# A change to a kernel

A Trainium2 kernel in raw Bass. Each change is traced through the code before it is run; then its result is given, and at the end why.

## The inputs

From the reference program:

~~~python
D_MODEL = 1024
BATCH = 1
SEQ = 512
DEPTH = 1
DEC_BATCH = 8
DEC_SEQ = 8
PAST_LEN = 4096
PAGE_SIZE = 128
N_META = 16
NORM_EPS = 1e-6
CONV_A_DIM = D_MODEL
CONV_A_W = 3
SSD_INNER = 2 * D_MODEL
SSD_HEADDIM = 64
SSD_HEADS = SSD_INNER // SSD_HEADDIM
SSD_STATE = 128
SSD_GROUPS = 4
SSD_HPG = SSD_HEADS // SSD_GROUPS
SSD_CONV_W = 4
SSD_CONV_DIM = SSD_INNER + 2 * SSD_GROUPS * SSD_STATE
SSD_CHUNK = 128
IN_DIM = 3 * CONV_A_DIM + SSD_INNER + SSD_CONV_DIM + SSD_HEADS + 2 * D_MODEL
PEER_HEADS = 8
N_KEYS = 128
N_EXPERTS = N_KEYS * N_KEYS
PEER_TOPK = 16
PEER_QDIM = 256
PEER_HALF = PEER_QDIM // 2
PEER_BLOCK = 256
kernel_name = 'hybrid_shortconv_ssd_peer_step'
_drawn_inputs = setup_inputs
def setup_inputs(seed: int = 0) -> dict:
    key = jax.random.key(seed)
    ks = jax.random.split(key, 32)
    f32 = jnp.float32
    nrm = lambda k, shape, scale: jax.random.normal(k, shape, f32) * scale
    dt_init = jnp.exp(jax.random.uniform(ks[10], (DEPTH, SSD_HEADS), f32, math.log(1e-3), math.log(1e-1)))
    return {
        'x_prompt': nrm(ks[0], (BATCH, SEQ, D_MODEL), 1.0),
        'x_sample': nrm(ks[1], (DEC_BATCH, DEC_SEQ, D_MODEL), 1.0),
        'state_conv_a': nrm(ks[2], (DEPTH, DEC_BATCH, CONV_A_W - 1, CONV_A_DIM), 1.0),
        'state_conv_ssd': nrm(ks[3], (DEPTH, DEC_BATCH, SSD_CONV_W - 1, SSD_CONV_DIM), 1.0),
        'state_ssm': nrm(ks[4], (DEPTH, DEC_BATCH, SSD_HEADS, SSD_HEADDIM, SSD_STATE), 0.1),
        'meta_tokens': nrm(ks[5], (N_META, D_MODEL), 1.0),
        'norm_mix_w': 1.0 + nrm(ks[6], (DEPTH, D_MODEL), 0.02),
        'w_in': nrm(ks[7], (DEPTH, D_MODEL, IN_DIM), D_MODEL ** -0.5),
        'conv_a_w': nrm(ks[8], (DEPTH, CONV_A_W, CONV_A_DIM), CONV_A_W ** -0.5),
        'w_a_out': nrm(ks[9], (DEPTH, CONV_A_DIM, D_MODEL), CONV_A_DIM ** -0.5),
        'ssd_conv_w': nrm(ks[11], (DEPTH, SSD_CONV_W, SSD_CONV_DIM), SSD_CONV_W ** -0.5),
        'ssd_conv_b': nrm(ks[12], (DEPTH, SSD_CONV_DIM), 0.01),
        'ssd_dt_bias': dt_init + jnp.log(-jnp.expm1(-dt_init)),
        'ssd_a_log': jnp.log(jax.random.uniform(ks[13], (DEPTH, SSD_HEADS), f32, 1.0, 16.0)),
        'ssd_d': 1.0 + nrm(ks[14], (DEPTH, SSD_HEADS), 0.1),
        'ssd_norm_w': 1.0 + nrm(ks[15], (DEPTH, SSD_INNER), 0.02),
        'w_ssd_out': nrm(ks[16], (DEPTH, SSD_INNER, D_MODEL), SSD_INNER ** -0.5),
        'w_o': nrm(ks[17], (DEPTH, D_MODEL, D_MODEL), D_MODEL ** -0.5),
        'norm_ffn_w': 1.0 + nrm(ks[18], (DEPTH, D_MODEL), 0.02),
        'peer_w_q': nrm(ks[19], (DEPTH, D_MODEL, PEER_HEADS * PEER_QDIM), D_MODEL ** -0.5),
        'peer_sub_keys': nrm(ks[20], (DEPTH, PEER_HEADS, 2, N_KEYS, PEER_HALF), PEER_HALF ** -0.5),
        'peer_u': nrm(ks[21], (DEPTH, N_EXPERTS, D_MODEL), D_MODEL ** -0.5),
        'peer_v': nrm(ks[22], (DEPTH, N_EXPERTS, D_MODEL), PEER_HEADS ** -0.5),
        'norm_final_w': 1.0 + nrm(ks[23], (D_MODEL,), 0.02),
    }
def setup_inputs(seed=0):
    import zlib
    import numpy as np
    out = dict(_drawn_inputs(seed))
    spreads = {}
    factors = {'ssd_conv_b': 3.666, 'ssd_norm_w': 8.775, 'norm_final_w': 24.361, 'norm_ffn_w': 12.853}
    for name, (base, spread) in spreads.items():
        noise = np.random.default_rng([zlib.crc32(name.encode()), seed]).standard_normal(out[name].shape)
        drawn = base * np.exp(spread * noise) if base else spread * noise
        out[name] = __import__('jax').numpy.asarray(drawn.astype(out[name].dtype))
    for name, factor in factors.items():
        out[name] = (out[name] * factor).astype(out[name].dtype)
    return out
~~~

## The kernel

This version passes the check below. Parts that the changes do not touch are left out, as marked.

~~~python
from contextlib import ExitStack
import concourse.bass as bass
from concourse import mybir
ALU = mybir.AluOpType
ACT = mybir.ActivationFunctionType
AX = mybir.AxisListType
F32 = mybir.dt.float32
F32R = mybir.dt.float32r
BF16 = mybir.dt.bfloat16
U32 = mybir.dt.uint32
P = 128
D = 1024
KT = D // P
N_META, SEQ = 16, 512
DEC_B, DEC_L = 8, 8
TP = N_META + SEQ
TS = DEC_B * DEC_L
T = TP + TS
HF = T // 2
HP = TP - HF
TK = T - N_META
HK = TK // 2
EPS = 1e-6
HEADS, HEADDIM, STATE = 32, 64, 128
GROUPS, HPG = 4, 8
GW = HPG * HEADDIM
XT = 2 * D // P
CT = XT + 2 * GROUPS
HA, HS = 2, 3
LA = HA + TP + DEC_B * (HA + DEC_L)
LS = HS + TP + DEC_B * (HS + DEC_L)
CHUNKS = [(0, N_META)] + [(N_META + P * c, P) for c in range(SEQ // P)] + [(TP, TS)]
NC = len(CHUNKS)
PH, NKEYS, TOPK = 8, 128, 16
# ... lines 35 to 37 left out
TT = [(ND, PH)] + [(t, PH) for t in range(0, ND - HALF, P)] + [(ND - HALF, PH // 2)]
# ... lines 39 to 45 left out
NT = 8
NQ = T // NT
# ... lines 48 to 56 left out
N_PICK = PH * TOPK
# ... lines 58 to 61 left out
assert M_GATE == TAIL
SEARCH = 6 * 2 * PH * (NKEYS + 192) + 6 * PH * (TOPK * TOPK + 192) + 2304 + 2 * 6400
# ... lines 64 to 69 stand in the diff
U_PARK = U_XBC + N_XBC
U_GA = U_PARK + N_PARK - N_PRE
U_AO = U_GA + N_GA
U_SO = U_AO + N_AO
U_WO = U_SO + N_SO
U_WQ = U_WO + N_WO
U_PEER = U_WQ + N_WQ
UNITS = U_PEER + 2 * NKEYS
PARKED = [*range(U_PRE, U_XBC), *range(U_PARK, U_GA)]
L_WO = U_SO + KT
L_SHIFT = U_WO - L_WO
TURN0 = 4
RAW = 4
# ... lines 83 to 100 left out
def gathers_after(m):
# ... lines 102 to 108 stand in the diff
    act_dram = nc.dram_tensor("activation_scratch", [TAIL, P, ND], F32).ap()
    base = ((nc.sbuf_base + 63) // 64) * 64
    end = nc.sbuf_usable_end
    with ExitStack() as ctx:
        def at(name, off, shape, dt=F32):
            n = 4
            for s in shape[1:]:
                n *= s
            assert base + off + n <= end, (name, off + n, end - base)
            return nc.alloc_sbuf_tensor_at(name, shape, dt, offset=base + off)
        def sem(name):
            return ctx.enter_context(nc.semaphore(name))
        TW = 4 * T
        LSB, LAB = ((4 * w + 31) // 32 * 32 for w in (LS, LA))
        def stack(start):
            pos = [start]
            def put(name, shape, dt=F32):
                n = 4
                for s in shape[1:]:
                    n *= s
                r = at(name, pos[0], shape, dt)
                pos[0] += (n + 31) // 32 * 32
                return r
            return put, pos
        const, pos = stack(0)
        ident = const("ident", [P, P])
# ... lines 135 to 138 left out
        iota = const("iota", [P, P])
        ones_r = const("ones", [P, P], F32R)
# ... lines 141 to 147 stand in the diff
        newa = const("newa", [P, KT, 1 + DEC_B, HA])
        news = const("news", [P, CT, 1 + DEC_B, HS])
        R_HT = pos[0]
        R_RING = R_HT + 2 * KT * TW
        R_XS = R_RING + (RAW + 4) * 4 * D
        R1 = R_XS + XT * TW
        R_TMP = R1 + 2 * KT * TW
        R_X = R_TMP + 18400
        R_MA = R_X + KT * TW
        h_hi = at("h_hi", R_HT, [P, KT, T], F32R)
        h_lo = at("h_lo", R_HT + KT * TW, [P, KT, T], F32R)
        m_hi = at("m_hi", R1, [P, KT, TK], F32R)
        m_lo = at("m_lo", R1 + KT * TW, [P, KT, TK], F32R)
        g_hi = at("g_hi", R_HT, [P, KT, TK], F32R)
        g_lo = at("g_lo", R_HT + KT * TW, [P, KT, TK], F32R)
        raw = at("raw", R_RING, [P, RAW, D])
# ... lines 164 to 166 left out
        xs = at("xs", R_XS, [P, XT, T])
        bc = at("bc", R1, [P, 2 * GROUPS, T])
        tmp = [at(f"tmp{i}", R_TMP + i * TW, [P, T]) for i in range(7)]
        sq, hf = tmp[0:2], tmp[2:4]
# ... lines 171 to 189 stand in the diff
        xde = scr("xde", [P, GW])
        ysb = scr("ysb", [P, GW])
# ... lines 192 to 198 left out
        stage = [scr(f"stage{i}", [P, T]) for i in range(2)]
        v_hi = at("v_hi", R1, [P, KT, T], F32R)
        v_lo = at("v_lo", R1 + KT * TW, [P, KT, T], F32R)
        line_a = at("line_a", R_TMP, [P, LA])
        cv_a = at("cv_a", R_TMP + LAB, [P, LA])
# ... lines 204 to 209 stand in the diff
        n_lo = at("n_lo", R_HT, [P, XT, T], F32R)
        sqg = [at(f"sqg{i}", R_HT + (XT - 4 + i) * TW, [P, TK]) for i in range(4)]
# ... lines 212 to 254 left out
        ps = ctx.enter_context(nc.psum_tensor("ps", [P, 8, 512], F32))
        acc = [ps[:, 0:2, 0:HF], ps[:, 2:4, 0:HF]]
        acck = [ps[:, 0:2, 0:HK], ps[:, 2:4, 0:HK]]
        ssp = ps[:, 4:6, 0:HF]
        inv = ps[:, 6:8, 0:HF]
        turned = ps[0:NQ, 7, 400:400 + NT]
# ... lines 261 to 266 left out
        ld = [sem(f"unit_loaded{i}") for i in range(RAW)]
# ... lines 268 to 270 left out
        s_unit = sem("unit_used")
# ... lines 272 to 277 stand in the diff
        s_ac = sem("scalar_chain")
        s_sq = sem("squares_ready")
        s_sqa = sem("squares_added")
        s_ss = sem("squares_summed")
        s_var = sem("mean_squares_ready")
        s_turn = sem("mean_squares_turned")
        s_vt = sem("mean_squares_copied")
        s_std = sem("deviation_ready")
        s_diag = sem("diagonals_ready")
# ... lines 287 to 289 left out
        s_h = sem("normed_split")
        s_cv = sem("conv_done")
        s_xbc = sem("xbc_ready")
        s_sp = sem("dt_for_exp")
        s_spe = sem("dt_exp_done")
# ... lines 295 to 313 left out
        s_parked = [sem("parked0"), sem("parked1")]
# ... lines 315 to 329 left out
        s_q = sem("queries_ready")
# ... lines 331 to 365 left out
        block = ctx.enter_context(nc.Block())
# ... lines 367 to 375 stand in the diff
            tail = line[:, h + TP:].rearrange("p (b r) -> p b r", b=DEC_B)
            return [(a[:, 0, :], line[:, h:h + HF]), (a[:, 1, 0:HP], line[:, h + HF:h + TP]),
# ... lines 378 to 380 left out
        def line_out(cv, h):
            return sample_view(cv[:, h + TP:])[:, :, 0:DEC_L]
        def c_(name, i):
# ... lines 384 to 397 stand in the diff
            with sp_.Fori(1, UNITS // RAW) as i:
                for r in range(RAW):
                    stream(i * RAW + r, r)
            for n in range(UNITS // RAW * RAW, UNITS):
                sp_.wait_ge(s_w, n - RAW + 1)
                sp_.dma_start(raw[:, n % RAW, :], units[n]).then_inc(ld[n % RAW], 16)
# ... lines 404 to 406 left out
            def link(ins):
                chain[0] += 1
                ins.then_inc(s_pc, 1)
                pool.wait_ge(s_pc, chain[0])
# ... lines 411 to 465 left out
        def _(pe):
# ... lines 467 to 482 left out
            def part(n, k0, k1, mov=(h_hi, h_lo), L=None):
                L = n if L is None else L
                if k0 == 0:
                    if L >= 2:
                        pe.wait_ge(s_accf[L % 2], L // 2)
                    pe.wait_ge(s_w, n + 1)
                unit(n, L, *mov, ks=(k0, k1))
            def tile(n, L, mov_hi, mov_lo, units_=1):
                if L >= 2:
                    pe.wait_ge(s_accf[L % 2], L // 2)
                for u in range(units_):
                    pe.wait_ge(s_w, n + u + 1)
# ... lines 495 to 523 stand in the diff
            def first_tile(n, L, mov, ready):
                units_ = mov[0].shape[1] // KT
                for k in range(KT * units_):
                    u, k1 = divmod(k, KT)
                    pe.wait_ge(ready, k + 1)
                    if k == 0:
                        pe.wait_ge(s_accf[L % 2], L // 2)
# ... lines 531 to 548 stand in the diff
                elif 0 < c <= NC:
                    pe.wait_ge(s_dTs, c)
                if 0 <= c < NC:
                    t0, w = CHUNKS[c]
                    pe.transpose(S0[0:w, 0:P], dq[:, t0:t0 + w], ident[:]).then_inc(s_dT, 1)
# ... lines 554 to 631 left out
            for n in range(U_GA + 1, U_AO):
                tile(n, n, h_hi, h_lo)
# ... lines 634 to 640 stand in the diff
            turn(1)
            part(U_AO + 1, 2, 6, v)
# ... lines 643 to 657 left out
                tile(U_SO + 2 * j, U_SO + j, n_hi, n_lo, 2)
# ... lines 659 to 670 stand in the diff
            def expert_unit(m, c, half, mov, t0, parts=None):
                par = (L0 + c) % 2
                pe.wait_ge(s_w, U_PEER + 1 + m)
                pe.wait_ge(s_accf[par], half)
                hi, lo = e_hi[c], w_lo[:, (U_PEER + c) % 2, :]
# ... lines 676 to 749 left out
            for k in range(KT):
                last = pe.transpose(turned_rows[:, k], osb[:, k * P:(k + 1) * P], ident[:])
# ... lines 752 to 758 stand in the diff
            chain = [0]
            def link(ins):
                chain[0] += 1
# ... lines 762 to 797 stand in the diff
                act.wait_ge(s_unit, n + 1)
# ... lines 799 to 827 stand in the diff
                    cv = cv_s[i % 2]
                    dst = xs[:, i, :] if i < XT else bc[:, i - XT, :]
                    act.activation(dst[:, 0:TP], cv[:, 0:TP], ACT.Silu, bias=c_("cb", i))
                    act.activation(sample_view(dst[:, TP:]), line_out(cv, HS), ACT.Silu, bias=c_("cb", i))\
                        .then_inc(s_xbc, 1)
# ... lines 833 to 912 left out
            act.dma_start(new_a, newa[:]).then_inc(s_out, 16)
# ... lines 914 to 920 stand in the diff
                    i0 = 4 * (g - 2)
# ... lines 922 to 924 left out
            act.wait_ge(s_unit, U_AO)
# ... lines 926 to 928 left out
            for g in range(GROUPS):
                for j in range(4 * g, 4 * g + 4):
# ... lines 931 to 935 left out
                    act.activation(kept(n_hi[:, j, :]), hf[j % 2][:, 0:TK], ACT.Copy).then_inc(s_nhi, 1)
            for j in range(KT):
                act.wait_ge(s_mf, j + 1)
                act.activation(m_hi[:, j, :], ma[:, j, :], ACT.Copy).then_inc(s_mhi, 1)
# ... lines 940 to 948 stand in the diff
                n = U_PEER + m
                step = 0 if i is None else i * (4 * quads)
# ... lines 951 to 964 stand in the diff
            def gelu(m, half, b, first=False):
# ... lines 966 to 968 left out
                act.wait_ge(s_unit, U_PEER + 1 + m)
                if m >= TAIL:
                    u = m - TAIL
                    act.activation(abuf[:, u // 4, u % 4, :], accp[par], ACT.Gelu).then_inc(s_accf[par], 1)
# ... lines 973 to 1076 left out
            act.activation(osb[:].rearrange("p (a t) -> p a t", a=2), acc_rows, ACT.Copy).then_inc(s_osb, 1)
            for m in range(2 * NKEYS - HS_, 2 * NKEYS):
                expert_hi(m)
# ... lines 1080 to 1086 stand in the diff
                act.dma_start(yT[:, k], yo[:, k, :]).then_inc(s_yd, 16)
# ... lines 1088 to 1090 left out
        def _(dve):
            chain = [0]
            def link(ins):
                chain[0] += 1
# ... lines 1095 to 1111 stand in the diff
                link(tt_(w, i, i, ALU.mult))
# ... lines 1113 to 1122 stand in the diff
                        if k >= 2:
                            dve.wait_ge(s_h, r * KT + k - 1)
                        stt(halves(hf[k % 2][:, 0:n]), halves(x[:, k, T - n:]), c_(w, k), inv[:, :, 0:n // 2],
                            ALU.mult, ALU.mult).then_inc(s_hf, 1)
                    if k:
                        i = k - 1
                        dve.wait_ge(s_hhi, r * KT + i + 1)
# ... lines 1130 to 1155 stand in the diff
            for c, (t0, n) in enumerate(CHUNKS[:-1]):
                last_c = dq[0:32, t0 + n - 1:t0 + n]
                ts_(sp[2][:, t0:t0 + n], dq[0:32, t0:t0 + n], last_c, -1.0, ALU.subtract, ALU.mult)
            cs = sample_view(dq[0:32, TP:T])
            tt_(sample_view(sp[2][:, TP:T]), cs[:, :, DEC_L - 1:DEC_L].to_broadcast([HEADS, DEC_B, DEC_L]), cs,
                ALU.subtract).then_inc(s_sp, 1)
# ... lines 1162 to 1167 left out
            link(tt_(bde[:], ident[0:HEADS, 0:HEADS].unsqueeze(2).to_broadcast([HEADS, HEADS, NE]),
# ... lines 1169 to 1186 stand in the diff
                dve.tensor_copy(news[:, j, 1:, :], sample_view(line[:, HS + TP:])[:, :, DEC_L:])
                stt(cv[:, 0:W], line[:, 3:W + 3], c_("cs", 4 * j + 3), cv[:, 0:W], ALU.mult, ALU.add)\
                    .then_inc(s_cv, 1)
            def head_rows(s):
                t0, n = CHUNKS[s // GROUPS]
                h0 = s % GROUPS * HPG
# ... lines 1193 to 1275 left out
            for i in range(KT):
# ... lines 1277 to 1280 left out
                C, X, B = (cxb[i % 2][:, a, :] for a in range(3))
# ... lines 1282 to 1297 left out
            def gate_group(g):
                dve.wait_ge(s_zl[g % 2], 16 * (g // 2 + 1))
                for j in range(4):
                    xj = kept(xs[:, 4 * g + j, :])
                    tt_(xj, xj, zb[g % 2][:, j, :], ALU.mult).then_inc(s_gz, 1)
            def branch_a_out(i):
                dve.wait_ge(s_unit, U_AO + i + 1)
# ... lines 1305 to 1311 stand in the diff
            for g in range(GROUPS):
# ... lines 1313 to 1325 left out
            for j in range(KT):
                L = U_SO + j
                if j % 4 == 0:
                    dve.wait_ge(s_gbl[j // 4], 16)
                dve.wait_ge(s_unit, U_SO + 2 * j + 2)
                link(tt_(halves(mt[j % 2][:]), acck[L % 2], halves(sgb[:, j, :]), ALU.mult))
                dve.sem_inc(s_accf[L % 2], 1)
                tt_(ma[:, j, :], ma[:, j, :], mt[j % 2][:], ALU.add).then_inc(s_mf, 1)
                dve.wait_ge(s_mhi, j + 1)
                tt_(m_lo[:, j, :], ma[:, j, :], m_hi[:, j, :].bitcast(F32), ALU.subtract).then_inc(s_m, 1)
# ... lines 1336 to 1347 stand in the diff
                xj = halves(kept(x[:, j, :]))
                link(tt_(xj, xj, acck[L % 2], ALU.add))
                dve.sem_inc(s_accf[L % 2], 1)
# ... lines 1351 to 1360 stand in the diff
            dve.wait_ge(s_out, 48)
# ... lines 1362 to 1508 left out
            tt_(xk, xk, turned_rows, ALU.add).then_inc(s_xs, 1)
            for u in range(KT):
                add_tile(NG - 1, u)
# ... lines 1512 to 1518 stand in the diff
                    ALU.mult, ALU.mult).then_inc(s_yo, 1)
def inputs_of(x_prompt, x_sample, state_conv_a, state_conv_ssd, state_ssm, meta_tokens, norm_mix_w, w_in,
# ... lines 1521 to 1523 left out
    A = lambda a: np.asarray(a)
    tokens = np.concatenate([A(meta_tokens), A(x_prompt)[0], A(x_sample).reshape(TS, D)], 0)
    xT = np.ascontiguousarray(tokens.reshape(T, KT, P).transpose(2, 1, 0))
# ... lines 1527 to 1533 left out
    units = np.empty((UNITS, P, D), wi.dtype)
# ... lines 1535 to 1550 left out
    keys = np.ascontiguousarray(A(peer_sub_keys)[0].transpose(3, 0, 1, 2).reshape(P, 2 * PH, NKEYS))
    colp = lambda a: A(a).reshape(-1, P).T
    cols = np.ascontiguousarray(np.concatenate([
        colp(norm_mix_w), colp(norm_ffn_w), colp(norm_final_w),
# ... lines 1555 to 1564 stand in the diff
            ssm_p=(P, GROUPS, GW), ssm_s=(P, GROUPS, DEC_B, GW))
def outputs_of(yT, new_a, new_s, ssm_p, ssm_s):
# ... lines 1567 to 1570 left out
    sp = ssm_p.transpose(1, 2, 0).reshape(1, 1, HEADS, HEADDIM, STATE)
# ... lines 1572 to 1587 left out
~~~

## The check

Each version is built for the chip and then run in the instruction-level simulator with its race detector on. The run must end, and the outputs must be finite and agree with the reference within bounds. A version can fail by a data race, a semaphore race, a deadlock, NaN or inf, wrong values, a read of memory that it has not written, or a refusal by the build. The simulator fills memory that was never written with NaN and refuses most reads of bytes that still belong to an earlier tile. The race detector takes semaphore waits and drains, with what follows from them, as order. Queue order serves between TensorE's matmuls and transposes, except in the row-tile case below; on another engine it does not order a compute instruction's write after an earlier compute instruction's read, whatever the distance. It also counts as data races, when nothing orders them, two engines on one PSUM bank and 32-partition quadrant, reads included; two matmuls from different row tiles of one tiling mode into one bank and quadrant; and two Pool instructions in which different Q7 cores both read or both write the same 16 partitions, the cores being counted from each operand's start partition. A wait on an engine's compute instruction covers its earlier compute instructions. Most reads of SBUF or PSUM bytes last written under another tensor's name are refused, padding included.

## Change 1, to the kernel above

~~~diff
--- before.py
+++ after.py
@@ -64,6 +64,10 @@
 N_DT, N_XBC, N_A, N_Z, N_GB, N_GA, N_AO, N_SO, N_WO, N_WQ = 1, CT, 3 * KT, XT, KT, KT, KT, 2 * KT, KT, 2 * KT
 N_PARK = N_A + N_Z + N_GB
 N_PRE = 4
+N_RAW = 5
+WARM = 20
+Q_RAW = 4
+XR = -(-T // P)
 U_DT = 0
 U_PRE = U_DT + N_DT
 U_XBC = U_PRE + N_PRE
@@ -102,7 +106,7 @@
     if m == UT[0] + 1:
         return range(UG)
     return [j + UG for j, (_, c) in enumerate(ROWS) if max(c + 2, UT[0] + 2) == m and j + UG < len(ROWS)]
-def trunk(nc, xT, units, keys, cols, heads, hist_a, hist_s, ssm_in, rows_u, rows_v,
+def trunk(nc, xT, x_rows, units, keys, cols, heads, hist_a, hist_s, ssm_in, rows_u, rows_v,
           yT, new_a, new_s, ssm_p, ssm_s):
     gate_dram = nc.dram_tensor("gate_scratch", [2 * NG, P, NB // 2, GI // 2 * SB], F32).ap()
     spill = nc.dram_tensor("parked_tiles", [N_PARK, P, T], F32).ap()
@@ -141,7 +145,7 @@
         ones = ones_r[:].bitcast(F32)
         fold = const("fold", [2 * HEADS, HEADS])
         col = const("col", [P, NCOLS])
-        hd = const("hd", [HEADS, 4])
+        hd = const("hd", [P, 4])
         A_HIST = pos[0]
         hista = const("hista", [P, KT, DEC_B, HA])
         hists = const("hists", [P, CT, DEC_B, HS])
@@ -171,19 +175,27 @@
         sqa = tmp[2]
         sums_row = tmp[4]
         root = at("root", R_TMP + 5 * TW, [NQ, 3, NT])
-        spread = at("spread", R_TMP + 6 * TW, [NQ, T])
+        root0 = at("root0", R_TMP + 5 * TW + 512, [P, 3, XR])
+        ss0 = at("ss0", R_TMP + 5 * TW + 1024, [P, XR])
+        spread = at("spread", R_TMP + 6 * TW, [P, T])
+        hu_hi = at("hu_hi", R_XS, [P, KT, T], F32R)
+        hu_lo = at("hu_lo", R_XS + KT * TW, [P, KT, T], F32R)
+        gu_hi = at("gu_hi", R_XS, [P, KT, TK], F32R)
+        gu_lo = at("gu_lo", R_XS + KT * TW, [P, KT, TK], F32R)
         R_C = R1 + 2 * GROUPS * TW
         line_s = [at(f"line_s{i}", R_C + i * LSB, [P, LS]) for i in range(2)]
         cv_s = [at(f"cv_s{i}", R_C + (2 + i) * LSB, [P, LS]) for i in range(2)]
         scr, spos = stack(R_C + 4 * LSB)
         dq = scr("dq", [P, T])
-        sp = [at(f"sp{i}", R_C + i * TW, [HEADS, T]) for i in range(4)]
         reset = scr("reset", [HEADS, T])
         cum2 = at("cum2", spos[0] - TW, [2 * HEADS, T], F32R)
         dqT = scr("dqT", [P, NC, P])
         NE = NC - 1 + DEC_B
         bde = scr("bde", [HEADS, HEADS, NE])
         dend = scr("dend", [P, HEADS, NE])
+        sp = [at(f"sp{i}", spos[0] + i * TW, [HEADS, T]) for i in range(4)]
+        pk = [at(f"pk{i}", spos[0] + (4 + i) * TW, [P, T // 4]) for i in range(4)]
+        rows = at("rows", spos[0] + 8 * TW, [P, XR, D])
         prev = scr("prev", [P, 3, DEC_B // 2, GW])
         wT = scr("wT", [P, HPG, P])
         xdt = scr("xdt", [P, GW])
@@ -204,6 +216,7 @@
         v_f = [at(f"v_f{i}", R_TMP + 2 * LAB + i * TW, [P, T]) for i in range(2)]
         cxb = [at("cxb0", R_X + 4 * TW, [P, 3, T]), at("cxb1", R_X - 3 * TW, [P, 3, T])]
         ma = at("ma", R_MA, [P, KT, TK])
+        qu = at("qu", R_MA, [P, Q_RAW, TK])
         sgb = at("sgb", R_X, [P, KT, TK])
         n_hi = at("n_hi", R_XS, [P, XT, T], F32R)
         zb = [at(f"zb{i}", R_X + 4 * i * TW, [P, 4, TK]) for i in range(2)]
@@ -272,6 +285,16 @@
         s_accf = [sem("acc0_read"), sem("acc1_read")]
         s_x = [sem(f"x_loaded{i}") for i in range(4)]
         s_in = sem("small_inputs_loaded")
+        s_col = sem("columns_loaded")
+        s_xt = [sem(f"token_rows_loaded{i}") for i in range(XR)]
+        s_us = sem("token_squares_summed")
+        s_uhi = sem("unscaled_hi")
+        s_u = sem("unscaled_split")
+        s_scl = sem("parked_scaled")
+        s_dts = sem("dt_scaled")
+        s_tap = sem("first_tap_done")
+        s_qu = sem("unscaled_queries_copied")
+        s_qs = sem("queries_scaled")
         s_c = sem("constants_made")
         s_pc = sem("pool_chain")
         s_dc = sem("vector_chain")
@@ -367,9 +390,7 @@
         def halves(a):
             return a.rearrange("p (a t) -> p a t", a=2)
         def squares_of(i):
-            if KT <= i < KT + XT:
-                return sqg[i % 4][:]
-            return sq[i % 2][:, 0:T if i < KT else TK]
+            return sqg[i % 4][:] if i < XT else sq[i % 2][:, 0:TK]
         def kept(a):
             return a[:, N_META:]
         def pieces(a, line, h):
@@ -384,14 +405,19 @@
             return col[:, COLS[name] + i:COLS[name] + i + 1]
         @block.sync
         def _(sp_):
+            sp_.dma_start(col[:], cols).then_inc(s_col, 16)
+            sp_.dma_start(raw[:, 0, :], units[0]).then_inc(ld[0], 16)
             for i in range(4):
                 sp_.dma_start(x[:, 2 * i:2 * i + 2], xT[:, 2 * i:2 * i + 2]).then_inc(s_x[i], 16)
-            sp_.dma_start(col[:], cols).then_inc(s_in, 16)
+            sp_.dma_start(raw[:, 1, :], units[1]).then_inc(ld[1], 16)
+            for i in range(XR):
+                sp_.dma_start(rows[:, i], x_rows[:, i]).then_inc(s_xt[i], 16)
+                if i == 2:
+                    sp_.dma_start(raw[:, 2, :], units[2]).then_inc(ld[2], 16)
             sp_.dma_start(hd[:, 0:2], heads).then_inc(s_in, 16)
+            sp_.dma_start(raw[:, 3, :], units[3]).then_inc(ld[3], 16)
             sp_.dma_start(hista[:], hist_a).then_inc(s_in, 16)
             sp_.dma_start(hists[:], hist_s).then_inc(s_in, 16)
-            for n in range(RAW):
-                sp_.dma_start(raw[:, n, :], units[n]).then_inc(ld[n], 16)
             def stream(n, r):
                 sp_.wait_ge(s_w, n - RAW + 1)
                 sp_.dma_start(raw[:, r, :], units[bass.ds(n, 1)].rearrange("a p k -> (a p) k")).then_inc(ld[r], 16)
@@ -495,29 +521,26 @@
                     unit(n + u, L, mov_hi, mov_lo, u * KT, u == 0, u == units_ - 1)
             def square_sum(i, first, last_one):
                 pe.wait_ge(s_sq, i + 1)
-                w = HF if i < KT else HK
                 for h in range(2):
-                    last = mm(ssp[:, h, 0:w], ones, squares_of(i)[:, h * w:(h + 1) * w],
+                    last = mm(ssp[:, h, 0:HK], ones, squares_of(i)[:, h * HK:(h + 1) * HK],
                               start=first, stop=last_one)
                 last.then_inc(s_ss, 1)
-            def square_sums(i0):
-                for k in range(KT):
-                    square_sum(i0 + k, k == 0, k == KT - 1)
             def added_squares(r):
                 pe.wait_ge(s_sqa, KT * (r - GROUPS))
-                for h in range(2):
-                    last = mm(ssp[:, h, 0:HK], ones, sqa[:, h * HK:(h + 1) * HK], start=True, stop=True)
-                last.then_inc(s_ss, 1)
+                nq = TK // NT
+                for i in range(NT):
+                    last = mm(turned[0:nq, i:i + 1], sqa[:, i * nq:(i + 1) * nq], ones[:, 0:1], start=True, stop=True)
+                last.then_inc(s_turn, 1)
             def turn(r):
-                pe.wait_ge(s_var, r + 1)
-                nq = (TK if r else T) // NT
+                pe.wait_ge(s_var, r)
+                nq = TK // NT
                 for i in range(NT):
                     last = mm(turned[0:nq, i:i + 1], sums_row[0:1, i * nq:(i + 1) * nq], ones[0:1, 0:1],
                               start=True, stop=True)
                 last.then_inc(s_turn, 1)
             def spread_out(r):
                 pe.wait_ge(s_diag, r + 1)
-                nq, w = (TK // NT, HK) if r else (NQ, HF)
+                nq, w = (TK // NT, HK) if r else (P, HF)
                 for h in range(2):
                     last = mm(inv[:, h, 0:w], ones[0:nq, :], spread[0:nq, h * w:(h + 1) * w], start=True, stop=True)
                 last.then_inc(s_inv, 1)
@@ -531,18 +554,25 @@
                     if k1 == 0:
                         pe.wait_ge(s_w, n + u + 1)
                     unit(n + u, L, *mov, u * KT, u == 0, u == units_ - 1, ks=(k1, k1 + 1))
-            def two_tiles(n, L, mov, h0):
+            def as_ready(n, L, mov, ready, count):
                 for k in range(KT):
-                    pe.wait_ge(s_h, h0 + k + 1)
+                    pe.wait_ge(ready, count + k + 1)
                     part(n, k, k + 1, mov, L)
-                    part(n + 1, k, k + 1, mov, L + 1)
             pe.wait_ge(s_c, 1)
-            square_sums(0)
-            turn(0)
+            for i in range(WARM):
+                mm(ps[:, 7, 0:P], ones_r[:], ones_r[:], start=True, stop=True)
+            hu = (hu_hi, hu_lo)
+            as_ready(U_DT, U_DT, hu, s_u, 0)
+            tile(U_DT + 1, U_DT + 1, *hu)
+            part(U_DT + 2, 0, 4, hu)
             spread_out(0)
-            two_tiles(U_DT, U_DT, (h_hi, h_lo), 0)
-            for n in range(U_DT + 2, U_PARK + 1):
-                tile(n, n, h_hi, h_lo)
+            part(U_DT + 2, 4, KT, hu)
+            for n in range(U_DT + 3, N_RAW):
+                tile(n, n, *hu)
+            as_ready(N_RAW, N_RAW, (h_hi, h_lo), s_h, 0)
+            for n in range(N_RAW, U_PARK + 1):
+                if n > N_RAW:
+                    tile(n, n, h_hi, h_lo)
                 c = n - U_XBC - TURN0
                 if c == 0:
                     pe.wait_ge(s_ds, 1)
@@ -634,7 +664,7 @@
             v = (v_hi, v_lo)
             def group_sums(g):
                 for j in range(4 * g, 4 * g + 4):
-                    square_sum(KT + j, j % 4 == 0, j % 4 == 3)
+                    square_sum(j, j % 4 == 0, j % 4 == 3)
             first_tile(U_AO, U_AO, v, s_v)
             group_sums(0)
             part(U_AO + 1, 0, 2, v)
@@ -659,12 +689,20 @@
             first_tile(U_WO, L_WO, (m_hi, m_lo), s_m)
             for j in range(1, KT):
                 tile(U_WO + j, L_WO + j, m_hi, m_lo)
-            added_squares(1 + GROUPS)
-            turn(1 + GROUPS)
+            gu, L = (gu_hi, gu_lo), U_WQ - L_SHIFT
+            for k in range(KT):
+                if k == 6:
+                    added_squares(1 + GROUPS)
+                pe.wait_ge(s_u, KT + k + 1)
+                part(U_WQ, k, k + 1, gu, L)
+            part(U_WQ + 1, 0, 4, gu, L + 1)
             spread_out(1 + GROUPS)
-            two_tiles(U_WQ, U_WQ - L_SHIFT, (g_hi, g_lo), KT)
-            for j in range(2, N_WQ):
-                tile(U_WQ + j, U_WQ - L_SHIFT + j, g_hi, g_lo)
+            part(U_WQ + 1, 4, KT, gu, L + 1)
+            for j in range(2, Q_RAW):
+                tile(U_WQ + j, L + j, *gu)
+            as_ready(U_WQ + Q_RAW, L + Q_RAW, (g_hi, g_lo), s_h, KT)
+            for j in range(Q_RAW + 1, N_WQ):
+                tile(U_WQ + j, L + j, g_hi, g_lo)
             pe.wait_ge(s_q, N_WQ)
             pe.wait_ge(s_key, 16)
             L0 = U_PEER - L_SHIFT
@@ -752,7 +790,6 @@
             last.then_inc(s_ot, 1)
             outputs(NG - 1, 1)
             added_squares(2 + GROUPS)
-            turn(2 + GROUPS)
             spread_out(2 + GROUPS)
         @block.scalar
         def _(act):
@@ -762,36 +799,23 @@
                 ins.then_inc(s_ac, 1)
                 act.wait_ge(s_ac, chain[0])
             def square(i, src):
-                a = i - KT - XT
+                a = i - XT
                 if a >= 2:
                     act.wait_ge(s_sqa, a - 1)
-                elif a < 0:
-                    n = 4 if i >= KT else 2
-                    if i >= n:
-                        act.wait_ge(s_ss, i - n + 1)
+                elif a < 0 and i >= 4:
+                    act.wait_ge(s_ss, i - 3)
                 act.activation(squares_of(i), src, ACT.Square).then_inc(s_sq, 1)
             def deviation(r):
                 act.wait_ge(s_vt, r + 1)
-                nq = (TK if r else T) // NT
-                act.activation(root[0:nq, 1, :], root[0:nq, 0, :], ACT.Sqrt).then_inc(s_std, 1)
-            def hi_parts(r, out):
-                for k in range(KT):
+                rt = root[0:TK // NT] if r else root0[:]
+                act.activation(rt[:, 1, :], rt[:, 0, :], ACT.Sqrt).then_inc(s_std, 1)
+            def hi_parts(r, out, ks=(0, KT)):
+                for k in range(*ks):
                     act.wait_ge(s_hf, r * KT + k + 1)
                     act.activation(out[:, k, :], hf[k % 2][:, 0:out.shape[2]], ACT.Copy).then_inc(s_hhi, 1)
-            for k in range(KT):
-                if k % 2 == 0:
-                    act.wait_ge(s_x[k // 2], 16)
-                square(k, x[:, k, :])
-            deviation(0)
-            hi_parts(0, h_hi)
-            act.wait_ge(s_in, 64)
-            act.wait_ge(s_unit, 1)
-            act.activation(halves(sp[0][:]), acc[0][0:HEADS], ACT.Identity, bias=hd[:, 0:1])
-            act.activation(halves(sp[1][:]), acc[0][0:HEADS], ACT.Abs, bias=hd[:, 0:1]).then_inc(s_accf[0], 1)
-            act.wait_ge(s_accf[0], 1)
-            act.activation(sp[2][:], sp[1][:], ACT.Exp, scale=-1.0).then_inc(s_spe, 1)
-            act.activation(hd[:, 2:3], hd[:, 1:2], ACT.Exp).then_inc(s_spe, 1)
-            def park(b):
+            def unscaled_hi(w, k, out):
+                act.activation(out[:, k, :], x[:, k, T - out.shape[2]:], ACT.Copy, scale=c_(w, k)).then_inc(s_uhi, 1)
+            def stage_copy(b):
                 n = PARKED[b]
                 if b >= 2:
                     act.wait_ge(s_parked[b % 2], 16 * (b // 2))
@@ -799,29 +823,64 @@
                 f = ACT.Copy if b < N_A else ACT.Silu if b < N_A + N_Z else ACT.Sigmoid
                 a, w = (acc, T) if b < N_A else (acck, TK)
                 act.activation(halves(stage[b % 2][:, 0:w]), a[n % 2], f).then_inc(s_accf[n % 2], 1)
+            def stage_out(b):
+                w = T if b < N_A else TK
+                act.dma_start(spill[b][:, 0:w], stage[b % 2][:, 0:w]).then_inc(s_parked[b % 2], 16)
+            def scaled_out(b):
+                act.wait_ge(s_scl, b + 1)
+                stage_out(b)
+            def park(b):
+                n = PARKED[b]
+                stage_copy(b)
                 act.wait_ge(s_accf[n % 2], n // 2 + 1)
-                act.dma_start(spill[b][:, 0:w], stage[b % 2][:, 0:w]).then_inc(s_parked[b % 2], 16)
-            park(0)
-            park(1)
+                stage_out(b)
+            act.wait_ge(s_col, 16)
+            for k in range(KT):
+                if k % 2 == 0:
+                    act.wait_ge(s_x[k // 2], 16)
+                unscaled_hi("mix", k, hu_hi)
+            for i in range(XR):
+                act.wait_ge(s_xt[i], 16)
+                act.activation(rows[:, i], rows[:, i], ACT.Square, accum_out=ss0[:, i:i + 1]).then_inc(s_us, 1)
+            act.wait_ge(s_unit, 1)
+            act.activation(halves(sp[0][:]), acc[0][0:HEADS], ACT.Copy).then_inc(s_accf[0], 1)
+            deviation(0)
+            stage_copy(0)
+            hi_parts(0, h_hi, (0, 2))
+            act.wait_ge(s_in, 48)
+            act.wait_ge(s_dts, 1)
+            link(act.activation(pk[0][:], pk[0][:], ACT.Identity, bias=hd[:, 0:1]))
+            link(act.activation(pk[1][:], pk[0][:], ACT.Abs))
+            act.activation(pk[2][:], pk[1][:], ACT.Exp, scale=-1.0).then_inc(s_spe, 1)
+            act.activation(hd[:, 2:3], hd[:, 1:2], ACT.Exp).then_inc(s_spe, 1)
+            scaled_out(0)
+            hi_parts(0, h_hi, (2, 3))
+            stage_copy(1)
+            hi_parts(0, h_hi, (3, 6))
+            scaled_out(1)
+            stage_copy(2)
+            hi_parts(0, h_hi, (6, KT))
+            stage_copy(3)
+            scaled_out(2)
+            scaled_out(3)
             act.wait_ge(s_sp, 1)
             act.activation(dq[64:96, :], dq[0:32, :], ACT.Exp).then_inc(s_de, 1)
             act.activation(sp[3][:], sp[2][:], ACT.Exp).then_inc(s_de, 1)
-            park(2)
-            park(3)
             for j in range(CT + 1):
                 if j < CT:
                     n = U_XBC + j
                     line = line_s[j % 2]
                     if j >= 2:
                         act.wait_ge(s_cv, j - 1)
-                    else:
-                        act.wait_ge(s_sp, 2)
                     act.activation(sample_view(line[:, HS + TP:])[:, :, 0:HS], hists[:, j], ACT.Copy)
                     act.wait_ge(s_unit, n + 1)
                     ps_ = pieces(acc[n % 2], line, HS)
                     act.activation(ps_[0][1], ps_[0][0], ACT.Copy)
                     act.activation(ps_[1][1], ps_[1][0], ACT.Copy)
                     act.activation(ps_[2][1], ps_[2][0], ACT.Copy).then_inc(s_accf[n % 2], 1)
+                    act.wait_ge(s_accf[n % 2], n // 2 + 1)
+                    act.activation(cv_s[j % 2][:, 0:LS - HS], line[:, 0:LS - HS], ACT.Copy, scale=c_("cs", 4 * j))\
+                        .then_inc(s_tap, 1)
                 if j:
                     i = j - 1
                     act.wait_ge(s_cv, i + 1)
@@ -914,7 +973,7 @@
             def group_squares(g):
                 for j in range(4 * g, 4 * g + 4):
                     act.wait_ge(s_gz, j + 1)
-                    square(KT + j, kept(xs[:, j, :]))
+                    square(j, kept(xs[:, j, :]))
                 if g + 2 < GROUPS:
                     load_z(g + 2)
                 else:
@@ -940,9 +999,24 @@
             act.dma_start(x[:], xT).then_inc(s_xr, 16)
             for k in range(KT):
                 act.wait_ge(s_x1, k + 1)
-                square(KT + XT + k, kept(x[:, k, :]))
+                unscaled_hi("ffn", k, gu_hi)
+                square(XT + k, kept(x[:, k, :]))
+            def query_copy(j, out):
+                L = U_WQ - L_SHIFT + j
+                act.wait_ge(s_unit, U_WQ + j + 1)
+                return act.activation(halves(out), acck[L % 2], ACT.Copy)
+            def unscaled_query(j):
+                query_copy(j, qu[:, j, :]).then_inc(s_qu, 1)
+                act.wait_ge(s_qu, j + 1)
+                act.sem_inc(s_accf[(U_WQ - L_SHIFT + j) % 2], 1)
             deviation(1 + GROUPS)
-            hi_parts(1, g_hi)
+            unscaled_query(0)
+            hi_parts(1, g_hi, (0, 2))
+            unscaled_query(1)
+            hi_parts(1, g_hi, (2, 6))
+            unscaled_query(2)
+            hi_parts(1, g_hi, (6, KT))
+            unscaled_query(3)
             act.wait_ge(s_h, 2 * KT)
             act.dma_start(key_sb[:], keys).then_inc(s_key, 16)
             def expert_hi(m, i=None, quads=1):
@@ -951,14 +1025,13 @@
                 act.wait_ge(ld[n % RAW], 16 * (n // RAW + 1) + (step * 4 if i is not None else 0))
                 act.wait_ge(s_unit, n - HS_ + 1 + step)
                 act.activation(e_hi[m % HS_], raw[:, n % RAW, :], ACT.Copy).then_inc(s_ehi, 1)
-            for j in range(N_WQ):
-                n, L = U_WQ + j, U_WQ - L_SHIFT + j
-                act.wait_ge(s_unit, n + 1)
-                link(act.activation(halves(q[:, j, :]), acck[L % 2], ACT.Copy))
-                act.sem_inc(s_accf[L % 2], 1)
+            for j in range(Q_RAW, N_WQ):
+                link(query_copy(j, q[:, j, :]))
+                act.sem_inc(s_accf[(U_WQ - L_SHIFT + j) % 2], 1)
                 act.sem_inc(s_q, 1)
                 if j == N_WQ - HS_:
                     act.wait_ge(s_out, 48)
+                    act.wait_ge(s_qs, Q_RAW)
                 if j >= N_WQ - HS_:
                     expert_hi(j - (N_WQ - HS_))
             L0 = U_PEER - L_SHIFT
@@ -1080,7 +1153,7 @@
             act.wait_ge(s_xs, 1)
             for k in range(KT):
                 act.wait_ge(s_x2, GI * (NG - 1) + k + 1)
-                square(2 * KT + XT + k, kept(x[:, k, :]))
+                square(KT + XT + k, kept(x[:, k, :]))
             deviation(2 + GROUPS)
             for k in range(KT):
                 act.wait_ge(s_yo, k + 1)
@@ -1095,17 +1168,7 @@
                 ins.then_inc(s_dc, 1)
                 dve.wait_ge(s_dc, chain[0])
             tt_, ts_, stt = dve.tensor_tensor, dve.tensor_scalar, dve.scalar_tensor_tensor
-            def rsqrt(r, scale, ss_done, between=None):
-                w_ = TK if r else T
-                nq = w_ // NT
-                dve.wait_ge(s_ss, ss_done)
-                ts_(halves(sums_row[0:1, 0:w_]), ssp[0:1, :, 0:w_ // 2], scale, EPS, ALU.mult, ALU.add)\
-                    .then_inc(s_var, 1)
-                if between:
-                    between()
-                v, i, w = (root[0:nq, k, :] for k in range(3))
-                dve.wait_ge(s_turn, r + 1)
-                dve.tensor_copy(v, turned[0:nq]).then_inc(s_vt, 1)
+            def inverse_root(r, v, i, w):
                 dve.wait_ge(s_vt, r + 1)
                 dve.wait_ge(s_std, r + 1)
                 link(dve.reciprocal(i, i))
@@ -1113,10 +1176,27 @@
                 link(tt_(w, w, v, ALU.mult))
                 link(ts_(w, w, -0.5, 1.5, ALU.mult, ALU.add))
                 link(tt_(i, i, w, ALU.mult))
-                tt_(spread[0:nq, 0:w_].rearrange("p (a b) -> p a b", a=NT),
-                    ident[0:nq, 0:nq].unsqueeze(1).to_broadcast([nq, NT, nq]),
-                    i.unsqueeze(2).to_broadcast([nq, NT, nq]), ALU.mult).then_inc(s_diag, 1)
-            def normed(r, w, out_lo, out_hi):
+            def diagonals(nq, n, i):
+                return tt_(spread[0:nq, 0:n * nq].rearrange("p (a b) -> p a b", a=n),
+                           ident[0:nq, 0:nq].unsqueeze(1).to_broadcast([nq, n, nq]),
+                           i.unsqueeze(2).to_broadcast([nq, n, nq]), ALU.mult)
+            def rsqrt(r, scale, ss_done, between=None):
+                nq = TK // NT
+                v, i, w = (root[0:nq, k, :] for k in range(3))
+                if ss_done:
+                    dve.wait_ge(s_ss, ss_done)
+                    ts_(halves(sums_row[0:1, 0:TK]), ssp[0:1, :, 0:HK], scale, EPS, ALU.mult, ALU.add)\
+                        .then_inc(s_var, 1)
+                    if between:
+                        between()
+                    dve.wait_ge(s_turn, r)
+                    dve.tensor_copy(v, turned[0:nq]).then_inc(s_vt, 1)
+                else:
+                    dve.wait_ge(s_turn, r)
+                    ts_(v, turned[0:nq], scale, EPS, ALU.mult, ALU.add).then_inc(s_vt, 1)
+                inverse_root(r, v, i, w)
+                diagonals(nq, NT, i).then_inc(s_diag, 1)
+            def normed(r, w, out_lo, out_hi, beside=None):
                 n = out_lo.shape[2]
                 for k in range(KT + 1):
                     if k < KT:
@@ -1130,26 +1210,63 @@
                         dve.wait_ge(s_hf, r * KT + i + 1)
                         tt_(out_lo[:, i, :], hf[i % 2][:, 0:n], out_hi[:, i, :].bitcast(F32), ALU.subtract)\
                             .then_inc(s_h, 1)
-            dve.wait_ge(s_in, 64)
-            rsqrt(0, 1.0 / D, KT)
+                    if beside:
+                        beside(k)
+            def unscaled_lo(i0, w, k, hi, lo):
+                dve.wait_ge(s_uhi, i0 + k + 1)
+                stt(lo[:, k, :], x[:, k, T - lo.shape[2]:], c_(w, k), hi[:, k, :].bitcast(F32), ALU.mult, ALU.subtract)\
+                    .then_inc(s_u, 1)
+            dve.memset(line_s[0][:, 0:HS], 0.0)
+            dve.memset(line_s[1][:, 0:HS], 0.0)
+            dve.wait_ge(s_c, 1)
+            for k in range(KT):
+                unscaled_lo(0, "mix", k, hu_hi, hu_lo)
+            v, i, w = (root0[:, k, :] for k in range(3))
+            dve.wait_ge(s_us, XR)
+            ts_(v, ss0[:], 1.0 / D, EPS, ALU.mult, ALU.add).then_inc(s_vt, 1)
+            inverse_root(0, v, i, w)
+            n = T // P
+            diagonals(P, n, i[:, 0:n])
+            tt_(spread[:, n * P:T], ident[:, 0:T - n * P], i[:, n:n + 1].to_broadcast([P, T - n * P]), ALU.mult)\
+                .then_inc(s_diag, 1)
+            dve.memset(reset[:], 1.0)
             dve.wait_ge(s_inv, 1)
-            normed(0, "mix", h_lo, h_hi)
-            dve.memset(reset[:], 1.0)
+            dve.wait_ge(s_accf[0], 1)
+            wq = T // 4
+            for i in range(4):
+                last = tt_(pk[0][HEADS * i:HEADS * (i + 1), :], sp[0][:, i * wq:(i + 1) * wq],
+                           inv[0:HEADS, i // 2, i % 2 * wq:(i % 2 + 1) * wq], ALU.mult)
+            last.then_inc(s_dts, 1)
+            def scale_parked(k):
+                b = {0: 0, 4: 1, 7: 2}.get(k)
+                if b is None:
+                    return
+                scale_stage(b)
+            def scale_stage(b):
+                n = PARKED[b]
+                dve.wait_ge(s_accf[n % 2], n // 2 + 1)
+                a = halves(stage[b % 2][:])
+                tt_(a, a, inv[:], ALU.mult).then_inc(s_scl, 1)
+            normed(0, "mix", h_lo, h_hi, scale_parked)
             dve.wait_ge(s_spe, 2)
-            link(ts_(sp[1][:], sp[2][:], 2.0, None, ALU.add))
-            link(dve.reciprocal(sp[1][:], sp[1][:]))
-            link(tt_(sp[1][:], sp[1][:], sp[2][:], ALU.mult))
-            link(tt_(sp[2][:], sp[1][:], sp[1][:], ALU.mult))
-            link(ts_(sp[3][:], sp[2][:], 2.0 / 17, 2.0 / 15, ALU.mult, ALU.add))
+            link(ts_(pk[1][:], pk[2][:], 2.0, None, ALU.add))
+            link(dve.reciprocal(pk[1][:], pk[1][:]))
+            link(tt_(pk[1][:], pk[1][:], pk[2][:], ALU.mult))
+            link(tt_(pk[2][:], pk[1][:], pk[1][:], ALU.mult))
+            link(ts_(pk[3][:], pk[2][:], 2.0 / 17, 2.0 / 15, ALU.mult, ALU.add))
             for k in (13, 11, 9, 7, 5, 3, 1):
-                link(tt_(sp[3][:], sp[3][:], sp[2][:], ALU.mult))
-                link(ts_(sp[3][:], sp[3][:], 2.0 / k, None, ALU.add))
-            link(tt_(sp[3][:], sp[3][:], sp[1][:], ALU.mult))
+                link(tt_(pk[3][:], pk[3][:], pk[2][:], ALU.mult))
+                link(ts_(pk[3][:], pk[3][:], 2.0 / k, None, ALU.add))
+            link(tt_(pk[3][:], pk[3][:], pk[1][:], ALU.mult))
             dve.memset(reset[:, 0:1], 0.0)
             dve.memset(reset[:, N_META:TP:P], 0.0)
             dve.memset(reset[:, TP:T:DEC_L], 0.0)
-            link(stt(dq[32:64, :], sp[0][:], 0.0, sp[3][:], ALU.max, ALU.add))
-            link(ts_(sp[1][:], dq[32:64, :], hd[:, 2:3], -1.0, ALU.mult, ALU.mult))
+            for i in range(4):
+                part_ = slice(HEADS * i, HEADS * (i + 1))
+                last = stt(dq[32:64, i * wq:(i + 1) * wq], pk[0][part_, :], 0.0, pk[3][part_, :], ALU.max, ALU.add)
+            link(last)
+            scale_stage(3)
+            link(ts_(sp[1][:], dq[32:64, :], hd[0:HEADS, 2:3], -1.0, ALU.mult, ALU.mult))
             link(dve.tensor_tensor_scan(dq[0:32, :], reset[:], sp[1][:], 0.0, ALU.mult, ALU.add))
             dve.tensor_copy(fold[0:HEADS, :], ident[0:HEADS, 0:HEADS])
             dve.tensor_copy(fold[HEADS:, :], ident[HEADS:2 * HEADS, HEADS:2 * HEADS])
@@ -1169,18 +1286,12 @@
                      sp[0][:, 0:NE].unsqueeze(1).to_broadcast([HEADS, HEADS, NE]), ALU.mult))
             link(dve.tensor_copy(cum2[0:HEADS, :], dq[0:HEADS, :]))
             tt_(cum2[HEADS:, :], dq[0:HEADS, :], cum2[0:HEADS, :].bitcast(F32), ALU.subtract)
-            dve.memset(line_s[0][:, 0:HS], 0.0)
-            dve.memset(line_s[1][:, 0:HS], 0.0)
             link(dve.memset(cm[:], 0.0))
             dve.sem_inc(s_ds, 1)
-            dve.sem_inc(s_sp, 1)
             for j in range(CT):
                 line, cv = line_s[j % 2], cv_s[j % 2]
                 W = LS - HS
-                dve.wait_ge(s_accf[(U_XBC + j) % 2], (U_XBC + j) // 2 + 1)
-                if j >= 2:
-                    dve.wait_ge(s_xbc, j - 1)
-                link(ts_(cv[:, 0:W], line[:, 0:W], c_("cs", 4 * j), None, ALU.mult))
+                dve.wait_ge(s_tap, j + 1)
                 link(stt(cv[:, 0:W], line[:, 1:W + 1], c_("cs", 4 * j + 1), cv[:, 0:W], ALU.mult, ALU.add))
                 link(stt(cv[:, 0:W], line[:, 2:W + 2], c_("cs", 4 * j + 2), cv[:, 0:W], ALU.mult, ALU.add))
                 dve.tensor_copy(news[:, j, 0, :], line[:, TP:HS + TP])
@@ -1305,7 +1416,7 @@
                 tt_(halves(ma[:, i, :]), halves(ma[:, i, :]), acck[(U_AO + i) % 2], ALU.mult)\
                     .then_inc(s_accf[(U_AO + i) % 2], 1)
             def group_root(g):
-                rsqrt(1 + g, 1.0 / GW, KT + 4 * g + 4, (lambda: gate_group(g + 1)) if g + 1 < GROUPS else None)
+                rsqrt(1 + g, 1.0 / GW, 4 * g + 4, (lambda: gate_group(g + 1)) if g + 1 < GROUPS else None)
             gate_group(0)
             branch_a_out(0)
             group_root(0)
@@ -1336,12 +1447,12 @@
             dve.wait_ge(s_xr, 16)
             def add_squares(r, k):
                 a = KT * (r - GROUPS - 1) + k
-                dve.wait_ge(s_sq, KT + XT + a + 1)
+                dve.wait_ge(s_sq, XT + a + 1)
                 if k == 1:
-                    tt_(sqa[:, 0:TK], squares_of(0)[:, 0:TK], squares_of(1)[:, 0:TK], ALU.add).then_inc(s_sqa, 2)
+                    tt_(sqa[:, 0:TK], squares_of(XT), squares_of(XT + 1), ALU.add).then_inc(s_sqa, 2)
                 else:
                     dve.wait_ge(s_sqa, a)
-                    tt_(sqa[:, 0:TK], sqa[:, 0:TK], squares_of(k % 2)[:, 0:TK], ALU.add).then_inc(s_sqa, 1)
+                    tt_(sqa[:, 0:TK], sqa[:, 0:TK], squares_of(XT + k), ALU.add).then_inc(s_sqa, 1)
             for j in range(KT):
                 L = L_WO + j
                 dve.wait_ge(s_unit, U_WO + j + 1)
@@ -1351,10 +1462,19 @@
                 dve.sem_inc(s_x1, 1)
                 if j >= 2:
                     add_squares(1 + GROUPS, j - 1)
+                if j >= 1:
+                    unscaled_lo(KT, "ffn", j - 1, gu_hi, gu_lo)
+            unscaled_lo(KT, "ffn", KT - 1, gu_hi, gu_lo)
             add_squares(1 + GROUPS, KT - 1)
-            rsqrt(1 + GROUPS, 1.0 / D, KT + XT + 1)
+            rsqrt(1 + GROUPS, 1.0 / D, 0)
             dve.wait_ge(s_inv, 2 + GROUPS)
             normed(1, "ffn", g_lo, g_hi)
+            dve.wait_ge(s_unit, U_WQ + Q_RAW)
+            for j in range(Q_RAW):
+                dve.wait_ge(s_qu, j + 1)
+                link(tt_(halves(q[:, j, :]), halves(qu[:, j, :]), inv[:, :, 0:HK], ALU.mult))
+                dve.sem_inc(s_q, 1)
+                dve.sem_inc(s_qs, 1)
             sample_cols = (g_hi[:, :, ND:].bitcast(F32), g_lo[:, :, ND:].bitcast(F32))
             dve.wait_ge(s_h, 2 * KT)
             tt_(g_sum[:], *sample_cols, ALU.add).then_inc(s_gp, 1)
@@ -1512,7 +1632,7 @@
                 if u >= 2:
                     add_squares(2 + GROUPS, u - 1)
             add_squares(2 + GROUPS, KT - 1)
-            rsqrt(2 + GROUPS, 1.0 / D, KT + XT + 2)
+            rsqrt(2 + GROUPS, 1.0 / D, 0)
             dve.wait_ge(s_inv, 3 + GROUPS)
             for k in range(KT):
                 stt(halves(yo[:, k, :]), halves(kept(x[:, k, :])), c_("fin", k), inv[:, :, 0:HK],
@@ -1555,10 +1675,13 @@
         A(conv_a_w)[0].reshape(3, KT, P).transpose(2, 1, 0).reshape(P, 3 * KT),
         A(ssd_conv_w)[0].reshape(4, CT, P).transpose(2, 1, 0).reshape(P, 4 * CT),
         colp(ssd_conv_b), colp(ssd_norm_w), colp(np.repeat(A(ssd_d)[0], HEADDIM))], 1))
-    heads = np.ascontiguousarray(np.stack([A(ssd_dt_bias)[0], A(ssd_a_log)[0]], 1))
+    heads = np.ascontiguousarray(np.tile(np.stack([A(ssd_dt_bias)[0], A(ssd_a_log)[0]], 1), (P // HEADS, 1)))
     hist = lambda a, n: np.ascontiguousarray(A(a)[0].reshape(DEC_B, -1, n, P).transpose(3, 2, 0, 1))
     ssm = np.ascontiguousarray(A(state_ssm)[0].reshape(DEC_B, GROUPS, GW, STATE).transpose(3, 1, 0, 2))
-    return dict(xT=xT, units=units, keys=keys, cols=cols, heads=heads, hist_a=hist(state_conv_a, KT),
+    x_rows = np.zeros((XR * P, D), tokens.dtype)
+    x_rows[:T] = tokens
+    x_rows = np.ascontiguousarray(x_rows.reshape(XR, P, D).transpose(1, 0, 2))
+    return dict(xT=xT, x_rows=x_rows, units=units, keys=keys, cols=cols, heads=heads, hist_a=hist(state_conv_a, KT),
                 hist_s=hist(state_conv_ssd, CT), ssm_in=ssm,
                 rows_u=A(peer_u)[0], rows_v=A(peer_v)[0])
 OUTS = dict(yT=(P, KT, TK), new_a=(P, KT, 1 + DEC_B, HA), new_s=(P, CT, 1 + DEC_B, HS),
~~~

### Trace

1. Hunks in order.
 - Constants: `N_RAW`, `WARM`, `Q_RAW`, and `XR = -(-T // P)` = 5 for T = 592.
 - `trunk` gains `x_rows`; `hd` grows to [P, 4].
 - SBUF: `root0`, `ss0`, wider `spread`, `hu_*` and `gu_*` at `R_XS`; `sp` moves to `spos[0]`; new `pk` and `rows`; `qu` at `R_MA`.
 - Semaphores: `s_col`, `s_xt`, `s_us`, `s_uhi`, `s_u`, `s_scl`, `s_dts`, `s_tap`, `s_qu`, `s_qs`.
 - `squares_of` is renumbered. Sync: new load order, with five `rows` loads.
 - PE: warm-up in bank 7, squares summed straight into `turned`, unscaled tiles first.
 - ACT: unscaled hi parts, token row squares, `stage_copy`/`scaled_out`, first tap of the convolution, `unscaled_query`.
 - DVE: `inverse_root`, `diagonals`, `unscaled_lo`, packed softplus, scaling of parked tiles and queries.
 - Host: tiled heads and padded `x_rows`.

2. Counts for the mean squares. `turn(r)` now waits `s_var >= r`. Round 0 no longer increments `s_var` or `s_turn`, so r = 1 waits for 1 and r = 4 for 4. Rounds 5 and 6 increment `s_turn` from `added_squares`, and `rsqrt` waits `s_turn >= r`. `s_vt`, `s_std` and `s_diag` still start with round 0, so their `r + 1` holds. These counts agree.

3. Squares. Group squares are now 0..15; the ring of four waits `s_ss >= i - 3` and the root waits `4 * g + 4`, so g = 0 waits 4 and g = 3 waits 16. Residual squares start at i = 16, a = 0. For k = 2, `square` waits `s_sqa >= 1`, met by the `then_inc(s_sqa, 2)` at k = 1. At k = 7 it waits 6, met by `add_squares` k = 5. In the last round a = 8 waits 7 and a = 15 waits 14, so no cycle appears.

4. New matmul form: `mm(turned[0:nq, i:i + 1], sqa[:, i * nq:(i + 1) * nq], ones[:, 0:1])`. With nq = 72 the stationary operand is [128, 72], the moving one [128, 1], the output [72, 1] in bank 7, columns 400 to 407. The shape is legal. Does a new start there clear another open group in bank 7? `inv` holds finished results, and the Trainium skill's PSUM page says `first_mm` clears bits, not data. Closed.

5. Could PE and DVE deadlock at `if k == 6: added_squares(1 + GROUPS)`? It needs `s_sqa` 8, which DVE produces after `unscaled_lo(KT, "ffn", KT - 1, ...)`. That and the last add need ACT's `unscaled_hi` and `square`, whose `s_sqa` waits step 3 traced, and ACT needs `s_x1` from the WO tiles already issued. No edge returns to the U_WQ tile. Closed.

6. Who orders `col` for DVE, which no longer waits `s_in`? `unscaled_lo` waits `s_uhi`, incremented by ACT after `act.wait_ge(s_col, 16)`; the `s_x` waits follow in the same way. `s_in` now totals 48 and the printed wait asks 48. Waits on `s_in` in left-out lines cannot be seen.

7. Placement of the new scratch, measured from R1, with TW = 4 * 592 = 2368.
 - `R_C` = 8 * 2368 = 18944. LS = 3 + 528 + 88 = 619, LSB = 2496, so the stack starts at 18944 + 9984 = 28928.
 - `dq` and `reset` end at 33664. `dqT` (6 * 128 * 4 = 3072) ends at 36736. `bde` and `dend`, 32 * 13 * 4 = 1664 each, end at 40064, which is `spos[0]`.
 - `sp[0]` is 40064 to 42432. The live `hf` tiles are `tmp[2:4]`, 42624 to 47360, so `sp[0]` clears them.
 - `pk[0]` is 49536 to 50128; `root0` starts at 37888 + 11840 + 512 = 50240. No overlap.
 - `pk[1]`, 51904 to 52496, enters `spread`, which starts at 52096; it is written after `s_dts`, hence after `s_inv`. Closed.
 - `rows` starts at 40064 + 8 * 2368 = 59008 and runs 5 * 4096 = 20480 bytes, to 79488.

8. What lies at 59008 to 79488? `R_TMP` = 37888, `R_X` = 37888 + 18400 = 56288, `R_MA` = 56288 + 18944 = 75232. So `rows` covers most of the region from `R_X` to `R_MA` and 4256 bytes of `R_MA`.
 The allocation of `x` is in left-out lines. Its size [P, 8, 592] is KT * TW, exactly the room at `R_X`. Can it be elsewhere?
 - `hu_*` and `gu_*` fill `R_XS` while `x` is read.
 - `g_hi`, `g_lo` fill `R_HT` while `normed(1, ...)` reads `x`.
 - `m_hi`, `m_lo` fill R1 while `x` receives the WO tiles.
 - `qu` takes `R_MA` between reads of `x` in `normed(1, ...)`.
 - The ring and `tmp` are in use.
 - Past `ma`, the printed regions already sum to 202208 bytes, and constants of over 8 KiB bring that to about 210000. The SBUF page gives about 208 KiB = 212992 usable, so another 18944 does not fit.
 By elimination `x` is at `R_X`: 56288 to 75232. Slab 1 is 58656 to 61024, and `rows[:, 0]` is 59008 to 63104. They overlap.

9. Is the overlap ordered? Sync issues `sp_.dma_start(x[:, 2 * i:2 * i + 2], ...)` four times, then `sp_.dma_start(rows[:, i], x_rows[:, i]).then_inc(s_xt[i], 16)` with no `wait_ge` between. The Trainium skill's DMA page states that two DMAs on one queue are not ordered by it; the completion semaphore is the order. So `rows[:, 0]` and `x` slabs 1 and 2 are two unordered writes to the same bytes.
 The reads suffer too. ACT's `unscaled_hi("mix", k, hu_hi)` reads x[:, 1] after `s_x[0]`, DVE's `unscaled_lo` reads it again, and `normed(0, ...)` later reads all of `x`. None of these is waited for by the `rows` loads. ACT then squares `rows` in place over the token slabs, so even ordered timing would leave `normed` reading another tensor's bytes.

10. Remaining places. `stage` lies after `ysb`, which ends at 40064 + 24576 + 4096 + 3 * 2048 = 74880, plus unseen lines. It may share `rows`' tail, but `deviation(0)` waits `s_vt`, which follows `dve.wait_ge(s_us, XR)`, so that reuse is ordered. `s_qs` counts 4 before `expert_hi`, and DVE reaches that after `s_qu` 4 without needing ACT's later queries; no deadlock. `pk[3]`, 56640 to 57232, lies in x slab 0 but is written after `normed(0, ...)` finished and DVE waited `s_hf`.

11. Weighing. The counts close; the storage of `rows` does not. On every schedule the first `rows` load overlaps `x` slabs with no order against the `x` load or its readers. A refused read under another name, or wrong values, would come after that. The one reserve is that the line allocating `x` is not printed. The forecast is a data race, first between the `rows` DMA and the `x` DMA or ACT's read of `x`.

Verdict before the run: it fails with a data race (chance of passing: 13 in 100).

### Result

The version failed with a data race.

~~~text
RaceCondition: Single-core race (core 0)
WRITE(rows_108) without proper synchronization with prior op WRITE(x_72) that updates x_loaded0 to 16, but this WRITE only waited on x_loaded0 >= 0. Both are SDMA packets (numbered per (queue, engine) ring, over the whole run, in the order their producers registered them): prior is packets on HWDGE queue of SP (qSPDynamicHW) engines 0,1,2,3,4,5,6,7,8,9,10,11,12,13,14,15 (#2 on engine 0); current is packets on HWDGE queue of SP (qSPDynamicHW) engines 0,1,2,3,4,5,6,7,8,9,10,11,12,13,14,15 (#7 on engine 0): same ring (engine 0), but no packet from #2 up to (not including) #7 carries DMB or WB, an [cut]
Prior Instruction I-191 :  SP DMACopy out=[dt.float32@x_72_set:[[4736, 128], [1, 1184]]] in=[dt.float32@xT_set:[[4736, 128], [1, 1184]]] queue=qSPDynamicHW mode=Copy oob_is_err=True cce_op=AluOpType.bypass single_packet=False ant_dge_precooked=True  update:S[x_loaded0]+=16
Current Instruction I-196 :  SP DMACopy out=[dt.float32@rows_108_set:[[5120, 128], [1, 1024]]] in=[dt.float32@x_rows_set:[[5120, 128], [1, 1024]]] queue=qSPDynamicHW mode=Copy oob_is_err=True cce_op=AluOpType.bypass single_packet=False ant_dge_precooked=True  update:S[token_rows_loaded0]+=16
~~~

## Trying a fix

Steps 8 and 9 found it: I-191 writes `x` slabs 0 and 1 (`x_loaded0`), I-196 writes `rows[:, 0]` over slab 1, waiting only for 0. `x` must survive, so a wait cannot cure this; `rows` needs dead bytes. `R_HT` is unused until `normed(0, ...)`.

~~~diff
--- before.py
+++ after.py
@@ -196,5 +196,5 @@
         sp = [at(f"sp{i}", spos[0] + i * TW, [HEADS, T]) for i in range(4)]
         pk = [at(f"pk{i}", spos[0] + (4 + i) * TW, [P, T // 4]) for i in range(4)]
-        rows = at("rows", spos[0] + 8 * TW, [P, XR, D])
+        rows = at("rows", R_HT, [P, XR, D])
         prev = scr("prev", [P, 3, DEC_B // 2, GW])
         wT = scr("wT", [P, HPG, P])
~~~

`rows` takes 20480 of the 37888 bytes at `R_HT`, clear of `x`, the ring and `hu_*`. The first `h_hi` write waits for `s_hf`, which follows `s_inv`, `s_diag` and `s_us` at 5, so every square is finished; `h_lo` comes later still. Semaphore counts stay the same. The remaining risk is a hidden second fault: `sp` and `pk` now share bytes with `prev`, whose load is in left-out lines. A pass is more likely than not. Chance of passing: 76 in 100.

The patched version passed the check.

The run confirms that the patched build has no reported race; it was not run on a chip. The patch cures the fault, adding no wait and giving up no overlap or part of the change. That `R_HT` is unused before `normed(0, ...)` holds in the printed lines; left-out lines were guessed at. The pass also answers the risk named for `prev`. No other printed place needs mending: `pk[3]` in slab 0 comes after its last read there.

## Why change 1 failed

The deciding rule is on the Trainium skill's DMA page: one queue does not order the writes of two DMAs; the completion semaphore does. Before the change there was no `rows` load, and the first `x` loads had these bytes to themselves until `normed(0, ...)` had read them.

A chip would be harmed: even with the loads landing in order, `rows` would replace tokens that `normed(0, "mix", ...)` still reads.

The trace in hindsight. The forecast was right. Steps 8 and 9 decided it, placing `x` at `R_X` and finding no wait between the two loads.

Step 8's sum of 202208 bytes recounts correctly: 108544 up to R1, 75232 from there to `R_MA`, and 18432 for `ma`, which is [P, KT, TK]. The printed constants exceed 8 KiB, so its elimination holds.

Step 8 rested on the left-out allocation of `x`; the result settles that `x` and `rows` overlap. Step 10 rested on unseen lines for `stage`. Its overlap of `pk[3]` with x slab 0 recounts correctly; the patched version keeps it and passes.

To carry over. When a new scratch tile is placed by a hand-computed offset in reused SBUF, compute its end against the next region base and check what is live there; two loads on one DMA queue into shared bytes need a completion wait between them.
